# A change to a kernel

A Trainium2 kernel in raw Bass. Each change is traced through the code before it is run; then its result is given, and at the end why.

## The inputs

From the reference program:

~~~python
D_MODEL = 1024
BATCH = 1
SEQ = 512
DEPTH = 1
HEAD_DIM = 64
N_HEADS_A = 4
N_HEADS_C = 4
N_HEADS_D = 4
CONV_CH = 4 * HEAD_DIM
CONV_K = 3
MIX_WIDTH = (N_HEADS_A + N_HEADS_C + N_HEADS_D) * HEAD_DIM + CONV_CH
N_GROUPS = MIX_WIDTH // HEAD_DIM
BLOCK = 128
CMP_LEN = 32
CMP_STRIDE = 16
CMP_HIDDEN = 256
SEL_BLOCK = 64
N_SELECT = 16
NSA_WINDOW = 512
N_NSA_BRANCH = 3
DILATED_CONFIGS = ((128, 1), (512, 4), (2048, 16))
D_FF = -(-(8 * D_MODEL) // (3 * 256)) * 256
A_COLS = N_HEADS_A * HEAD_DIM + 6 * HEAD_DIM + N_NSA_BRANCH * N_HEADS_A
IN_COLS = A_COLS + 3 * CONV_CH + 3 * N_HEADS_C * HEAD_DIM + 3 * N_HEADS_D * HEAD_DIM
NEG_INF = -1e30
FORCE_SCORE = 1e6
RMS_EPS = 1e-6
DEPTH_2 = 4
N_MIXERS = 4
N_A = (DEPTH_2 + 3) // 4
N_B = (DEPTH_2 + 2) // 4
N_C = (DEPTH_2 + 1) // 4
N_D = DEPTH_2 // 4
A_HEADS = 4
A_DV = D_MODEL // A_HEADS
A_DK = A_DV // 2
A_CHUNK = 64
A_IN = 2 * A_HEADS * A_DK + 2 * A_HEADS * A_DV + 2 * A_HEADS
B_HEAD_DIM = 64
B_WINDOW = 128
def setup_inputs(seed=0):
    out = dict(first_inputs(seed))
    for name, value in second_inputs(seed + 1).items():
        if name != "x":
            out[name + "_2"] = value
    return out
def setup_inputs(seed=0):
    import zlib
    import numpy as np
    out = dict(_drawn_inputs(seed))
    spreads = {}
    factors = {'g_q_nsa': 8.0,
     'g_k_cmp': 8.0,
     'g_k_slc': 8.0,
     'g_k_win': 8.0,
     'pe_k_cmp': 6.171,
     'g_q_dil': 8.0,
     'g_k_dil': 6.82,
     'g_out': 3.294,
     'g_ffn': 4.542,
     'ada_b_2': 5.364,
     'mlstm_norm_2': 64.0,
     'swa_sinks_2': 8.0,
     'hgrn_lower_bounds_2': 5.836,
     'hgrn_norm_2': 8.0,
     'diff_norm_2': 31.824}
    for name, (base, spread) in spreads.items():
        noise = np.random.default_rng([zlib.crc32(name.encode()), seed]).standard_normal(out[name].shape)
        drawn = base * np.exp(spread * noise) if base else spread * noise
        out[name] = jnp.asarray(drawn.astype(out[name].dtype))
    for name, factor in factors.items():
        out[name] = (out[name] * factor).astype(out[name].dtype)
    return out
~~~

## The kernel

This version passes the check below. Parts that the changes do not touch are left out, as marked.

~~~python
from collections import namedtuple
from contextlib import ExitStack, contextmanager
import numpy as np
import concourse.bass as bass
import concourse.mybir as mybir
F32 = mybir.dt.float32
F32R = mybir.dt.float32r
I32 = mybir.dt.int32
ACT = mybir.ActivationFunctionType
ALU = mybir.AluOpType
AX_X = mybir.AxisListType.X
P = 128
S = 512
D = 1024
DT = D // P
HD = 64
FF = 2816
FT = FF // P
TT = S // P
SLOT = 8 * P
RING = 4
LEAD = 4
EARLY = 3
ADA_RING = 2
CMP_LEN, CMP_STRIDE = 32, 16
NCMP = (S - CMP_LEN) // CMP_STRIDE + 1
NSA_HEADS = 4
NEG = -1e30
BIG = 3e38
ALPHA = 8 ** 0.25
LAYERS = 4
PARTS = ["first", 0, 1, 2, 3]
LAM_INIT = [0.8 - 0.6 * float(np.exp(-0.3 * i)) for i in range(LAYERS)]
ROPE_THETA = 500000.0
SCALE = HD ** -0.5
SLOPES = [2.0 ** -(i + 1) for i in range(8)]
SLOPES_A, SLOPES_D = SLOPES[0::2], SLOPES[1::2]
W_IN_COLS = np.cumsum([0, 256, 64, 64, 64, 64, 64, 64, 12, 256, 256, 256, 256, 256, 256, 256, 256, 256])
(C_QA, C_KC, C_VC, C_KS, C_VS, C_KW, C_VW, C_GT, C_CB, C_CC, C_CU,
 C_QC, C_KCC, C_VCC, C_QD, C_KD, C_VD) = (int(v) for v in W_IN_COLS[:-1])
FIRST_TILES = ([C_QA, C_QA + P, C_CB, C_CB + P, C_QC, C_QC + P, C_QD, C_QD + P, C_KC, C_KS, C_KW,
                C_CC, C_CC + P, C_CU, C_CU + P, C_KCC, C_KCC + P, C_KD, C_KD + P])
FIRST_VALUES = [C_VCC, C_VCC + P, C_VD, C_VD + P]
MLSTM_TILES = [c for h in range(4) for c in (h * P, 512 + h * P)]
MLSTM_VALUES = [1024 + j * P for j in range(8)]
SWA_ORDER = [8, 0, 1, 2, 3, 4, 5, 6, 7]
SWA_TILES = [j * P for j in SWA_ORDER]
SWA_VALUES = [9 * P]
HGRN_TILES = [j * P for j in range(16)]
HGRN_VALUES = [2048 + j * P for j in range(8)]
DIFF_ORDER = [*range(8, 16), *range(8)]
DIFF_TILES = [j * P for j in DIFF_ORDER]
DIFF_VALUES = [2048 + j * P for j in range(8)]
VALUES_AND_BLOCKS = "bbvbbbvbbbvv"
TILE_ORDER = {1: SWA_ORDER, 3: DIFF_ORDER}
ROPE_PARTNER = [*range(8, 16), *range(8), *range(16, 32)]
IN_PROJ = {"first": (FIRST_TILES, FIRST_VALUES), 0: (MLSTM_TILES, MLSTM_VALUES), 1: (SWA_TILES, SWA_VALUES),
# ... lines 58 to 64 stand in the diff
    counted = {}
    for step in HG_STEPS:
        for hd, lv in step:
            if lv in levels:
                counted[hd, lv] = len(counted) + 1
    return counted
def hg_tiles(level):
    apart = max(HG_WIDTH[level], 32) if level > 5 else 0
# ... lines 73 to 81 stand in the diff
NORM_SUMS = {"first": 7, 0: 2, 3: 0}
NORM_COLS = {"in": 2 * TT, "first": 2 * TT, 0: TT, 2: TT, 3: TT}
NORM_EARLY = {"in": 4, "first": 7, 0: 3, 2: 6, 3: 6}
NORM_SPREAD = {"first": (2, 4), 0: (4, 5), 2: (4, 5), 3: (4, 5)}
COLS = {}
def _columns():
    at = 0
    for name, width in [("g_mix", 8), ("g_ffn", 8), ("g_out", 8), ("g_q_nsa", 1), ("g_k_slc", 1), ("g_k_win", 1),
                        ("g_k_cmp", 1), ("g_q_dil", 1), ("g_k_dil", 1), ("conv_w", 6), ("pe", 32), ("gate_w", 96),
                        ("b_gate", 12), ("w2", 256), ("ada_b", 192), ("ln_g", 64), ("ln_b", 64),
                        ("mlstm_gw", 64), ("mlstm_b", 2), ("mlstm_norm", 8), ("sinks", 16), ("lower", 32),
                        ("hgrn_norm", 8), ("diff_norm", 1), ("diff_lambda", 256)]:
        COLS[name] = (at, width)
        at += width
    return at
NCOLS = _columns()
KEPT = {"ident": 128, "ones": 128, "block64": 128, "eps6": 1, "tiny": 1, "eps6_32": 1, "eps5": 1}
LAYER_CONST = 1024
BIG_CONST = 3 * S
def constants():
    p, f = np.arange(P)[:, None], np.arange(P)[None, :]
    u = np.arange(S)[None, :]
    ident = (p == f).astype(np.float32)
    kept = np.concatenate([ident, np.ones((P, P)), (p // HD == f // HD) / HD, np.full((P, 1), 1e-6),
                           np.full((P, 1), 1e-19), np.full((P, 1), 32 * 32 * 1e-6), np.full((P, 1), 1e-5)], 1).astype(np.float32)
    dist = p + (S - P) - u
    causal = np.where(dist >= 0, 0.0, NEG)
    mult = (dist <= 128).astype(int) + (dist % 4 == 0) + (dist % 16 == 0)
    logmult = np.where((dist >= 0) & (mult > 0), np.log(np.maximum(mult, 1)) / SCALE, NEG)
    big = np.concatenate([dist, causal, logmult], 1).astype(np.float32)
    layer = np.zeros((5, P, LAYER_CONST), np.float32)
    t = np.arange(TT)[:, None] * P
    dc = (p[:, :, None] + t[None]) - (np.arange(NCMP) * CMP_STRIDE + CMP_LEN - 1)[None, None, :]
    dc = dc.reshape(P, TT * NCMP)
    layer[0, :, 0:124] = dc
    layer[0, :, 124:248] = dc >= 0
    layer[0, :, 248:372] = np.where(dc >= 0, 0.0, NEG)
    layer[0, :, 384:512] = p >= f
    layer[0, :, 512:640] = p < f
    layer[0, :, 640:768] = np.where(p < f, 0.0, NEG)
    layer[0, :, 768:896] = (p % 32 == 16 * (f // HD))
    layer[1, :, 768:896] = layer[4, :, 768:896] = layer[3, :, 896:] = (p % 32 == 0)
    for h in range(4):
        layer[1, h, h * P:(h + 1) * P] = 1.0
    layer[1, :, 512:640] = np.where(p <= f, 0.0, -NEG)
    inv = np.zeros((P, 1), np.float32)
    for b in (0, HD):
        for j in range(16):
            inv[b + j, 0] = np.float32(-1.0 if j < 8 else 1.0) * np.float32(ROPE_THETA) ** np.float32(-(j % 8) * 2.0 / 16)
    band = (P + p) - np.arange(2 * P)[None, :]
    for at in (2, 4):
        layer[at, :, 128:129] = inv
    layer[2, :, 256:512] = np.where((band >= 0) & (band < 128), 0.0, NEG)
    row, late = p % 32, f[:, 0:32]
    layer[3, :, 0:32] = row == late
    for lv in range(1, 6):
        b = 1 << (lv - 1)
        layer[3, :, lv * 32:(lv + 1) * 32] = (row // (2 * b) == late // (2 * b)) & (row % (2 * b) < b) & (late % (2 * b) >= b)
    layer[4, :, 256:768] = causal
    return kept, big, layer
PARTS_SPLIT = 3 * DT + FT
def mix_steps(part):
# ... lines 144 to 166 left out
def stream_length(parts):
    n = 0
    for part in parts:
        tiles, values = IN_PROJ[part]
        n += len(tiles) + len(values) + n_gates(part) + (8 if part == "first" else 0) + DT + 2 * FT + 3 * DT
    return n
def program(nc, xT, wstream, ada, cond, cols, kept, bigc, layerc, pos, yT, parts):
    slots_total = stream_length(parts)
    ctx = ExitStack()
    with ctx:
        base = 16512
        top = [0]
        def place(name, shape, dt, at=None):
# ... lines 180 to 197 left out
        kp = place("kept", [P, sum(KEPT.values())], F32)
# ... lines 199 to 220 left out
        for name, at, more in (("first", s1, h_at + 5 * S), ("late", big + 13312, big + 13312 + 3104)):
# ... lines 222 to 270 left out
        bank = [ctx.enter_context(nc.psum_tensor(f"bank{b}", [P, S], F32)) for b in range(8)]
# ... lines 272 to 316 left out
        names = ["const_loaded", "layer_const_loaded", "pos_loaded", "hi_done", "lo_done", "slot_used", "lin_free", "value_done",
# ... lines 318 to 322 left out
                 "gate_out", "blk_ready", "blk_hi_done", "blk_lo_done", "cmp_raw", "cmp_turned", "cmp_hidden", "cmp_act", "cmp_mm", "cmp_sq",
# ... lines 324 to 334 left out
        def job(q, k, width, bias_ap, values, sink=None, off=0, new_sink=False):
            return dict(q=q, k=k, w=width, bias=bias_ap, v=values, sink=sink, off=off, new_sink=new_sink)
# ... lines 337 to 438 left out
        def _(sp):
# ... lines 440 to 494 left out
            for at, part in enumerate(parts):
                tiles, values = IN_PROJ[part]
# ... lines 497 to 500 left out
                load_slots(len(tiles) + len(values) + n_gates(part))
# ... lines 502 to 513 left out
        def _(pool):
# ... lines 515 to 527 left out
            def hgrn():
                pool.wait_ge(sm.hg_ready, 1)
                for s, step in enumerate(HG_STEPS):
# ... lines 531 to 539 left out
                    if s in HG_LOW:
                        low(n["slot"])
                        n.add(slot=1)
            def input_low(tile, scaled, chunks=range(DT)):
                for c in chunks:
# ... lines 545 to 578 left out
            for at, part in enumerate(parts):
                tiles, values = IN_PROJ[part]
                inputs = len(tiles) + len(values) + n_gates(part) + (8 if part == "first" else 0)
# ... lines 582 to 613 left out
                if part == 2:
                    low_to(first_slot + len(tiles) + len(values) + LEAD)
# ... lines 616 to 624 left out
        def _(pe):
# ... lines 626 to 636 left out
            def m_tile(k, mt, i, step, mt_step, hi, lo, chunks, parts_from=None):
# ... lines 638 to 640 left out
                for s, m in enumerate(chunks):
                    if parts_from is not None:
                        pe.wait_ge(sm.part_lo, parts_from + c0 + m)
                    slot_products(k + s, i, step,
                                  [(bank[mt % 4][:, 0:hi.shape[2]], c, hi[:, c0 + c, :], lo[:, c0 + c, :])
                                   for c in range(m)], s == 0, s == len(chunks) - 1)
# ... lines 647 to 652 left out
            def linear(tiles, hi, lo, chunks, after_second=None):
                k, mt, per = n["slot"], n["mt"], len(chunks)
                done = 0
                if mt < 4:
                    for q in range(4):
                        m_tile(k + q * per, mt + q, 0, 0, 0, hi, lo, chunks)
# ... lines 659 to 662 left out
                if count:
                    with loop(pe, count) as i:
                        for q in range(4):
                            m_tile(k + (done + q) * per, mt + done + q, i, 4 * per, 4, hi, lo, chunks)
                for q in range(done + 4 * count, tiles):
                    m_tile(k + q * per, mt + q, 0, 0, 0, hi, lo, chunks)
# ... lines 669 to 732 left out
            def residual_tiles(done, hi, lo, chunks, sums, parts_from=None):
                k, mt, per = n["slot"], n["mt"], len(chunks)
                summed = 0
                for q in range(done, DT + 1):
                    if q < DT:
                        m_tile(k + (q - done) * per, mt + q - done, 0, 0, 0, hi, lo, chunks,
# ... lines 739 to 1019 left out
            def stick_breaking():
# ... lines 1021 to 1036 left out
                def values(hd):
                    e, b = hd % 2, HD * (hd % 2)
                    wait(pe, sm.st_out, hd - 1)
                    pe.wait_ge(sm.st_attn, hd + 1)
                    for j in range(TT):
                        op = mm(bank[6 + e][b:b + HD, j * P:S], first_v[:, j, hd * HD:(hd + 1) * HD],
                                st_z[e][:, SO[j]:SO[j] + CW[j]], start=j == 0, stop=j == TT - 1)
                    op.then_inc(sm.st_pv, 1)
# ... lines 1045 to 1052 left out
                values(0)
                scores(3)
                values(1)
                suffixes(2)
                suffixes(3)
                values(2)
                values(3)
# ... lines 1060 to 1067 left out
            def gate_piece(g, out, chunks):
                k = n["slot"] + g
                if chunks[0] == 0:
                    wait(pe, sm.gate_kept, n["gate"] + g)
                    pe.wait_ge(sm.lo_done, k + 1)
                r = k % RING
                for c in chunks:
                    mm(out, w_hi[r][:, c, :], h_hi[:, c, :], start=c == 0, stop=False)
                    mm(out, w_hi[r][:, c, :], h_lo[:, c, :], start=False, stop=False)
                    op = mm(out, w_lo[r][:, c, :], h_hi[:, c, :], start=False, stop=c == DT - 1)
                if chunks[-1] == DT - 1:
                    op.then_inc(sm.slot_used, 1)
# ... lines 1080 to 1083 left out
                        for at, row in ((0, 4), (16, 6)):
                            op = turn(bank[4][:, at + 4 * t:at + 4 * t + 4], ml_r[0:4, row, t * P:(t + 1) * P],
                                      ident[0:4, 0:4])
                    op.then_inc(sm.ml_turn, 1)
            score_at = [bank[1][:, 0:512], bank[3][:, 0:384], bank[4][:, 0:256], bank[3][:, 384:512]]
            def mlstm():
                items = out_norms(0)
                pe.wait_ge(sm.ml_w, 1)
                def scores(hd):
                    q, k = proj[:, 2 * hd, :], proj[:, 2 * hd + 1, :]
                    wait(pe, sm.ml_a, hd)
                    mm(bank[0][:, :], lc[0:4, hd * P:(hd + 1) * P], ml_r[0:4, 5, :], start=True, stop=True)
                    for j in range(TT):
                        op = mm(score_at[j], k[:, j * P:(j + 1) * P], q[:, j * P:S], start=True, stop=True)
                    op.then_inc(sm.ml_spread, 1)
                scores(0)
                for g in range(2):
                    gate_piece(g, bank[5][:, :], range(DT))
                for hd in range(4):
                    a = ml_a[hd % 2]
                    if hd < 3:
                        scores(hd + 1)
                    pe.wait_ge(sm.ml_a, hd + 1)
                    if hd == 3:
                        pe.wait_ge(sm.ml_ms, 1)
                    for t in range(TT):
                        for j in range(t + 1):
                            at = CO[j] + (t - j) * P
                            op = mm(ml_den[:, 4 * hd + t:4 * hd + t + 1], a[:, at:at + P], one, start=j == 0, stop=j == t)
                    op.then_inc(sm.ml_den, 1)
                    if hd == 3:
                        pe.wait_ge(sm.gate_kept, n["gate"] + 8)
                        for t in range(2):
                            out_spread(0, items, t)
                    wait(pe, sm.ml_out, 2 * hd)
                    for e in range(2):
                        for j in range(TT):
                            op = mm(bank[6 + e][:, j * P:S], ml_v[:, j, hd * 256 + e * P:hd * 256 + (e + 1) * P],
                                    a[:, CO[j]:CO[j] + CW[j]], start=j == 0, stop=j == TT - 1)
                        op.then_inc(sm.ml_num, 1)
                    if hd < 3:
                        gate_piece(2 * hd + 2, bank[5][:, :], range(DT))
                        if hd == 2:
                            pe.wait_ge(sm.ml_dd, 1)
                        group_sum(0, items, hd)
                        gate_piece(2 * hd + 3, bank[5][:, :], range(DT))
                n.add(slot=8, gate=8)
            def hgrn():
                def values(hd):
                    pe.wait_ge(sm.hg_unpacked, hd + 1)
                    pe.wait_ge(sm.hg_diag, HG_DIAG[hd, 7])
                    pe.wait_ge(sm.hg_wide, 2 * hd + 2)
                    wait(pe, sm.hg_out, hd - 1)
                    wait(pe, sm.g_kept, hd - 1)
                    for j in range(TT):
                        op = mm(bank[6 + hd % 2][:, j * P:S], hg_v[:, j, hd * P:(hd + 1) * P],
                                hg_p[hd % 2][:, j, 0:CW[j]], start=j == 0, stop=j == TT - 1)
                    op.then_inc(sm.hg_pv, 1)
                items = out_norms(2)
                pe.wait_ge(sm.hg_ready, 1)
                for s, step in enumerate(HG_STEPS):
                    if s - 1 in HG_SQUARE:
                        group_sum(2, items, HG_SQUARE[s - 1])
# ... lines 1147 to 1157 stand in the diff
                        if lv >= 2:
                            pe.wait_ge(sm.hg_early, HG_K[hd, lv])
                        if lv == 9:
                            wait(pe, sm.hg_wide, 2 * hd)
                            for j in range(2):
                                op = mm(bank[2][:, j * 256:(j + 1) * 256], kk[:, j * P:(j + 1) * P], qq[:, 256:S],
                                        start=True, stop=True)
                        elif lv == 8:
                            wait(pe, sm.hg_wide, 2 * hd - 1)
                            for j in (0, 2):
                                op = mm(bank[0][:, j * 64:j * 64 + P], kk[:, j * P:(j + 1) * P],
                                        qq[:, (j + 1) * P:(j + 2) * P], start=True, stop=True)
                        else:
                            m = HG_SLOT[hd, lv]
                            if m > 3:
                                user = HG_USER[m - 3]
                                if user in HG_PUT:
                                    pe.wait_ge(sm.hg_put, HG_PUT[user])
                                else:
                                    pe.wait_ge(sm.hg_diag, HG_DIAG[user])
                            for early, late, width in hg_tiles(lv):
                                row, at = early % P, late if lv > 5 else early // P * 32
                                op = mm(bank[3 + m % 3][row:row + width, at:at + width], kk[:, early:early + width],
                                        qq[:, late:late + width], start=True, stop=True)
                        op.then_inc(sm.hg_mm, 1)
                n.add(slot=8, gate=8)
                values(7)
                for t in range(2):
                    out_spread(2, items, t)
            def ffn(sums):
                early_tiles()
                linear(2 * FT - EARLY, h_hi, h_lo, [8])
                residual_tiles(0, hid_hi, hid_lo, [8, 8, 6], sums, parts_from=n["part"])
                n.add(part=FT)
            pe.wait_ge(sm.const_loaded, 48)
            for at, part in enumerate(parts):
                tiles, values = IN_PROJ[part]
                n.add(lc=2 if part == "first" else 1)
                if part == "first":
                    first_tile()
                    first_gates()
                    root_spread()
                    turn(bank[7][:, 0:P], rt[0][:, 0:P], ident).then_inc(sm.rms_turned, 1)
                    linear(len(tiles) - 1, h_hi, h_lo, [8], gate_turns)
                else:
                    early_tiles()
                    if part == 0:
                        mlstm_gates()
                    linear(len(tiles) - EARLY, h_hi, h_lo, [8])
                if part == "first":
                    first_values()
                else:
                    value_tiles(len(values), mlstm_rows if part == 0 else None)
                pe.wait_ge(sm.layer_const_loaded, 16 * n["lc"])
                pe.wait_ge(sm.lin_free, n["mt"])
                if part == "first":
                    first_mixer()
                elif part == 0:
                    mlstm()
                elif part == 1:
                    idle_products(6, 2)
                    pe.wait_ge(sm.mix_ready, n["mix"] + 1)
                    attention(swa_units(), AT["late"], side=(6,), dense=6)
# ... lines 1221 to 1237 left out
        def _(act):
# ... lines 1239 to 1407 left out
            def first_projections():
# ... lines 1409 to 1411 left out
                fn(gates, gates, ACT.Sigmoid).then_inc(sm.gate_out, 1)
# ... lines 1413 to 1472 left out
                    elif step == 14:
                        act.wait_ge(sm.att_out, 3 * TT)
                        group_squares("first", items, 6)
                    elif step == 17:
                        group_root("first", items, 0)
                attention(dil_units(), AT["first"], between)
            def rope_tables():
                n.add(rt=1)
                for f in range(2):
                    act.wait_ge(sm.rope_ang, 2 * n["rt"] - 1 + f)
                    fn(rope_cs[:, 1 - f, :], rope_cs[:, 1 - f, :], ACT.Sin).then_inc(sm.rope_ready, 1)
            def gate_evicted(g, at, out, function):
                act.wait_ge(sm.slot_used, n["slot"] + 1)
                fn(at, out, function).then_inc(sm.gate_kept, 1)
                split_ahead(1)
            def mlstm_gates():
                split_ahead(8)
                act.wait_ge(sm.ml_pre, 1)
                link(fn(ml_r[0:4, 2, :], ml_r[0:4, 1, :], ACT.Abs))
                link(fn(ml_r[0:4, 2, :], ml_r[0:4, 2, :], ACT.Exp, scale=-1.0))
                fn(ml_r[0:4, 2, :], ml_r[0:4, 2, :], ACT.Ln, bias=1.0).then_inc(sm.ml_log, 1)
                split_ahead(2)
                act.wait_ge(sm.ml_pre, 2)
                fn(ml_r[0:4, 6, :], ml_r[0:4, 2, :], ACT.Exp, scale=-1.0).then_inc(sm.ml_rows, 1)
                split_ahead(4)
                split_ahead(2)
            def mlstm():
                items = out_norms(0)
                act.wait_ge(sm.ml_w, 1)
                for hd in range(4):
                    act.wait_ge(sm.ml_diag, hd + 1)
                    for j in range(TT - 1):
                        fn(ml_e[:, CO[j] + P:CO[j] + CW[j]], bank[0][:, (j + 1) * P:S], ACT.Exp, scale=-1.0,
                           bias=ml_w[:, 4 * j + hd:4 * j + hd + 1])
                    for j in range(TT):
                        op = fn(ml_e[:, CO[j]:CO[j] + P], ml_d[:, j * P:(j + 1) * P], ACT.Exp, scale=-1.0,
                                bias=ml_w[:, 4 * j + hd:4 * j + hd + 1])
                    op.then_inc(sm.ml_exp, 1)
                    if hd:
                        act.wait_ge(sm.ml_out, 2 * hd)
                        group_squares(0, items, hd - 1)
                    gate_evicted(2 * hd, proj[:, 8 + 2 * hd, :], bank[5][:, :], ACT.Sigmoid)
                    gate_evicted(2 * hd + 1, proj[:, 9 + 2 * hd, :], bank[5][:, :], ACT.Sigmoid)
                n.add(gate=8)
                group_root(0, items, 0)
            def hgrn_gates():
                mt = n["mt"]
                split_ahead(8)
                act.wait_ge(sm.hg_lb, 1)
                fn(lb_w[:, 0:32], lb_w[:, 0:32], ACT.Exp).then_inc(sm.hg_lbe, 1)
                split_ahead(6)
                for h0 in (0, 4):
                    for hd in range(h0, h0 + 4):
                        act.wait_ge(sm.lin_free, mt + 9 + hd)
                        fn(hg_k[:, hd, :], proj[:, 8 + hd, :], ACT.Sigmoid, scale=-1.0)
                        fn(proj[:, 8 + hd, :], proj[:, 8 + hd, :], ACT.Sigmoid).then_inc(sm.hg_sig, 1)
                    split_ahead(2)
                split_ahead(6)
            def hgrn():
                def gate_out(g):
                    act.wait_ge(sm.hg_late, HG_Q[g, 2])
                    act.wait_ge(sm.hg_early, HG_K[g, 2])
# ... lines 1535 to 1542 stand in the diff
                            act.wait_ge(sm.hg_late, HG_Q[hd + 1, 3])
                            act.wait_ge(sm.hg_early, HG_K[hd + 1, 3])
                        act.wait_ge(sm.hg_out, hd + 1)
                        group_squares(2, items, hd)
                    for hd, lv in step:
                        weights = hg_p[hd % 2]
                        if lv in (6, 7):
                            level = bank[3 + HG_SLOT[hd, lv] % 3][:, :].rearrange("p (t q) -> p t q", t=TT)
                            act.wait_ge(sm.hg_mm, HG_MM[hd, lv])
                            if lv == 6:
                                wait(act, sm.hg_pv, hd - 1)
                                fn(weights[0:32, :, 32:64], level[0:32, :, 32:64], ACT.Copy)
                                fn(weights[64:96, :, 96:128], level[64:96, :, 96:128], ACT.Copy).then_inc(sm.hg_diag, 1)
                                act.wait_ge(sm.hg_put, HG_PUT[hd, 5])
                                for row in range(0, P, 32):
                                    op = fn(weights[row:row + 32, :, row:row + 32], hg_w[hd % 2][row:row + 32, :, :], ACT.Copy)
                                op.then_inc(sm.hg_unpacked, 1)
                            else:
                                fn(weights[0:64, :, 64:128], level[0:64, :, 64:128], ACT.Copy).then_inc(sm.hg_diag, 1)
                        elif lv == 8:
                            act.wait_ge(sm.hg_mm, HG_MM[hd, lv])
                            fn(weights[:, 0, 128:256], bank[0][:, 0:128], ACT.Copy)
                            fn(weights[:, 2, 128:256], bank[0][:, 128:256], ACT.Copy).then_inc(sm.hg_wide, 1)
                        elif lv == 9:
                            act.wait_ge(sm.hg_mm, HG_MM[hd, lv])
                            fn(weights[:, 0, 256:512], bank[2][:, 0:256], ACT.Copy)
                            fn(weights[:, 1, 128:384], bank[2][:, 256:512], ACT.Copy).then_inc(sm.hg_wide, 1)
                gate_out(7)
                n.add(gate=8)
                group_root(2, items, 0)
            def ffn():
                k, mt, m0, p0 = n["slot"], n["mt"], n["m"], n["part"]
                def up(q, i):
                    wait(act, sm.part_lo, p0 + q - 1 + 4 * i)
                    act.wait_ge(sm.slot_used, k + 2 * q + 1 + 8 * i)
                    fn(sil[q % 2], bank[(mt + 2 * q) % 4][:, :], ACT.Silu).then_inc(sm.sil_done, 1)
                    split(k + 2 * q + LEAD, i, 8)
                    split(k + 2 * q + 1 + LEAD, i, 8)
                    act.wait_ge(sm.lin_free, mt + 2 * q + 2 + 8 * i)
                    act.wait_ge(sm.const_loaded, 48)
                    fn(hid_hi[:, q + 4 * i, :], sil[q % 2], ACT.Copy).then_inc(sm.part_hi, 1)
                with act.Fori(0, 5) as i:
                    for q in range(4):
                        up(q, i)
                for q in range(20, 22):
                    up(q, 0)
                n.add(slot=2 * FT, mt=2 * FT, part=FT)
            sil = [lc[:, r * S:(r + 1) * S] for r in range(2)]
            act.wait_ge(sm.const_loaded, 48)
            def first_input():
                def square(c):
                    wait(act, sm.n_sum, c - 1)
                    fn(sq[c % 2][:, :], x[:, c, :], ACT.Square).then_inc(sm.n_sq, 1)
                def scaled_high(c):
                    fn(h_hi[:, c, :], x[:, c, :], ACT.Identity, scale=col("g_mix", c)).then_inc(sm.part_hi, 1)
                for squares, slot, highs in (((0, 1), None, (0, 1)), ((2, 3), 0, (2,)), ((4,), None, (3,)), ((), 1, (4,)),
                                             ((5,), None, (5, 6, 7)), ((), 2, ()), ((6, 7), 3, ())):
                    for c in squares:
                        square(c)
                    if slot == 3:
                        fn(act_spare, ones[:, 0:1], ACT.Sqrt)
                    if slot is not None:
                        split(slot)
                    for c in highs:
                        scaled_high(c)
                n.add(sq=DT, part=DT)
                act.wait_ge(sm.n_sum, DT)
                fn(rt[0][:, 0:P], bank[6][:, 0:P], ACT.Sqrt, bias=eps6_32, scale=32 * 32 / D).then_inc(sm.n_root, 1)
            for at, part in enumerate(parts):
                tiles, values = IN_PROJ[part]
                n.add(lc=2 if part == "first" else 1)
                if part == "first":
                    first_input()
                if part == "first":
                    cond_silu()
                if part == "first":
                    first_projections()
                elif part == 0:
                    mlstm_gates()
                elif part == 2:
                    hgrn_gates()
                elif part == 3:
                    split_ahead(12)
                    act.wait_ge(sm.lam_in, 1)
                    fn(lam_w[:, 2:4], lam_w[:, 0:2], ACT.Exp).then_inc(sm.lam_exp, 1)
                    split_ahead(len(tiles) + len(values) - 12)
                else:
                    split_ahead(len(tiles) + len(values))
                n.add(mt=len(tiles) + len(values))
                if part in ("first", 1):
                    fn(act_spare, ones[:, 0:1], ACT.Exp)
                act.wait_ge(sm.lin_free, n["mt"])
                act.wait_ge(sm.layer_const_loaded, 16 * n["lc"])
                if part == "first":
# ... lines 1637 to 1683 left out
        def _(dve):
# ... lines 1685 to 1766 left out
            def keep(tiles, values, between=lambda t: None, order=None, row=None):
# ... lines 1768 to 1775 left out
                if len(values) == 1:
                    v.tensor_copy(swa_v.rearrange("p t g d -> p (t g d)"), tile_done(1)[:, :]).then_inc(sm.lin_free, 1)
                else:
                    for t, out in enumerate(values):
# ... lines 1780 to 1995 left out
            def first_values():
# ... lines 1997 to 2014 left out
                dve.wait_ge(sm.gate_out, 1)
# ... lines 2016 to 2043 left out
            def stick_breaking():
# ... lines 2045 to 2060 left out
                def output(hd):
                    dve.wait_ge(sm.st_pv, hd + 1)
                    b = HD * (hd % 2)
                    v.tensor_copy(half(4 + hd // 2, hd), bank[6 + hd % 2][b:b + HD, :]).then_inc(sm.st_out, 1)
# ... lines 2065 to 2070 left out
                output(0)
                scaled(2)
                keep(2)
                output(1)
# ... lines 2075 to 2078 left out
                output(2)
                output(3)
# ... lines 2081 to 2142 left out
            def mlstm():
# ... lines 2144 to 2156 left out
                def output(hd):
                    for e in range(2):
                        dve.wait_ge(sm.ml_num, 2 * hd + e + 1)
                        v.tensor_copy(proj[:, 2 * hd + e, :], bank[6 + e][:, :]).then_inc(sm.ml_out, 1)
# ... lines 2161 to 2176 left out
                def before(t):
                    if t == 1:
                        sizes(1)
                        output(3)
# ... lines 2181 to 2185 left out
                for hd in range(3):
                    diagonal(hd + 1)
                    output(hd)
# ... lines 2189 to 2201 left out
                                    col("lower", 0, 32).rearrange("p (l c) -> p l c", l=4),
                                    top.unsqueeze(1).to_broadcast([P, 4, 8]), ALU.subtract).then_inc(sm.hg_lb, 1)
                elif t == 12:
                    dve.wait_ge(sm.hg_lbe, 1)
                    link(v.tensor_reduce(top, e.rearrange("p (l c) -> p c l", l=4), AX_X, ALU.add))
                    v.tensor_tensor(lb, e[:, 8:16], e[:, 16:24], ALU.add)
                    v.tensor_tensor(one_lb, e[:, 0:8], e[:, 24:32], ALU.add)
                    link(v.reciprocal(top, top))
                    v.tensor_tensor(lb, lb, top, ALU.mult)
                    link(v.tensor_tensor(one_lb, one_lb, top, ALU.mult))
                elif t == 15:
                    for hd in range(8):
                        f = proj[:, 8 + hd, :]
                        dve.wait_ge(sm.hg_sig, hd + 1)
                        v.tensor_scalar(hg_k[:, hd, :], hg_k[:, hd, :], one_lb[:, hd:hd + 1], None, ALU.mult)
                        op = v.tensor_scalar(f, f, one_lb[:, hd:hd + 1], lb[:, hd:hd + 1], ALU.mult, ALU.add)
                    link(op)
                    for b in (2, 4, 8, 16):
                        pairs = hg_pow[b // 2].rearrange("p (n h) -> p n h", h=2)
                        link(v.tensor_tensor(hg_pow[b], pairs[:, :, 0], pairs[:, :, 1], ALU.mult))
                elif t == 19:
                    for weights in hg_p:
                        for j in range(TT):
                            v.memset(weights[:, j, 0:P], 0.0)
                    for packed in hg_w:
                        v.memset(packed[:, :, :], 0.0)
                    for b in (32, 64, 128):
                        pairs = hg_pow[b // 2].rearrange("p (n h) -> p n h", h=2)
                        op = v.tensor_tensor(hg_pow[b], pairs[:, :, 0], pairs[:, :, 1], ALU.mult)
                        if b < 128:
                            link(op)
                    op.then_inc(sm.hg_ready, 1)
                    dve.wait_ge(sm.hg_ready, 1)
            def hgrn():
                def late_update(hd, lv):
                    if lv == 0:
                        return
                    wait(dve, sm.hg_mm, HG_MM[hd, lv - 1])
                    if lv == 1:
                        late, factor = proj[:, hd, :], proj[:, 8 + hd, :]
                    else:
                        b = HG_WIDTH[lv - 1]
                        late, factor = halves(proj[:, hd, :], b)[1], hg_factor(hd, b, 0)
                        if lv == 9:
                            late, factor = late[:, 1:2, :], factor[:, 1:2, :]
                    v.tensor_tensor(late, late, factor, ALU.mult).then_inc(sm.hg_late, 1)
                def put(hd, lv):
                    if lv >= 6:
                        return
                    dve.wait_ge(sm.hg_mm, HG_MM[hd, lv])
                    wait(dve, sm.hg_put, HG_PUT[hd, lv] - 1)
                    if lv == 0:
                        wait(dve, sm.hg_unpacked, hd - 1)
                    mask = lc[:, lv * 32:(lv + 1) * 32]
                    v.copy_predicated(hg_w[hd % 2][:, :, :],
                                      mask.bitcast(I32).unsqueeze(1).to_broadcast([P, TT, 32]),
                                      bank[3 + HG_SLOT[hd, lv] % 3][:, 0:P].rearrange("p (t q) -> p t q", t=TT)
                                      ).then_inc(sm.hg_put, 1)
                def keep_sum(hd):
                    dve.wait_ge(sm.g_sum, n["gsum"] + hd + 1)
                    v.tensor_copy(norm_columns(2, hd, hd + 1), norm_sums(2, hd, hd + 1)).then_inc(sm.g_kept, 1)
                def output(hd):
# ... lines 2264 to 2276 stand in the diff
                keep_sum(6)
                group_inverse(2, items, 0)
                output(7)
                n.add(slot=8)
                group_norm(items, 0, NORM_SPREAD[2])
                group_norms(2, items, lambda t: keep_sum(7) if t == 3 else None)
            def lambdas():
                a = col("diff_lambda", 0, 256).rearrange("p (l d) -> p l d", l=4)
                prod = small[:, 0:128].rearrange("p (l d) -> p l d", l=2)
                link(v.tensor_tensor(prod, a[:, 0:4:2, :], a[:, 1:4:2, :], ALU.mult))
                v.tensor_reduce(lam_w[:, 0:2], prod, AX_X, ALU.add).then_inc(sm.lam_in, 1)
                v.tensor_scalar(lam_w[:, 5:6], col("diff_norm"), 1.0 - LAM_INIT[3], None, ALU.mult)
            def lambda_out():
                dve.wait_ge(sm.lam_exp, 1)
                link(v.tensor_tensor(lam, lam_w[:, 3:4], lam_w[:, 2:3], ALU.subtract))
                link(v.tensor_scalar(lam, lam, -LAM_INIT[3], None, ALU.add))
            def ffn(ahead, layer):
                k, mt, p0, s0, a0, cg = n["slot"], n["mt"], n["part"], n["sil"], n["ada"], n["cg"]
                def ada_slot(a, kc, i):
                    dve.wait_ge(ada_loaded[a % ADA_RING], 16 * (a // ADA_RING + 1) + 64 * i)
                    w = ada_raw[a % ADA_RING][:, :]
                    v.tensor_tensor_reduce(w, w, cond_row[:, :], 1.0, 0.0, ALU.mult, ALU.add,
                                           ada_part[:, kc:kc + 1]).then_inc(sm.ada_used, 1)
                def ada_out(g, i):
                    dve.wait_ge(sm.ada_used, a0 + 8 * g + 8 + 8 * i)
                    v.tensor_tensor(mod[ahead % 2][:, bass.ds(8 * g + 8 * i, 8)], ada_part[:, :],
                                    co[:, bass.ds(COLS["ada_b"][0] + 48 * ahead + 8 * g + 8 * i, 8)],
                                    ALU.add).then_inc(sm.ada_mod, 1)
                    dve.wait_ge(sm.ada_mod, cg + g + 1 + i)
                def up(q, i):
                    dve.wait_ge(sm.sil_done, s0 + q + 1 + 4 * i)
                    dve.wait_ge(sm.slot_used, k + 2 * q + 2 + 8 * i)
                    v.tensor_tensor(sil[q % 2], bank[(mt + 2 * q + 1) % 4][:, :], sil[q % 2],
                                    ALU.mult).then_inc(sm.lin_free, 2)
                    dve.wait_ge(sm.part_hi, p0 + q + 1 + 4 * i)
                    v.tensor_tensor(hid_lo[:, q + 4 * i, :], sil[q % 2], hid_hi[:, q + 4 * i, :].bitcast(F32),
                                    ALU.subtract).then_inc(sm.part_lo, 1)
                if ahead is not None:
                    n.add(cond=1)
                    dve.wait_ge(sm.cond_done, n["cond"])
                with dve.Fori(0, 5) as i:
                    for q in range(4):
                        if ahead is not None:
                            ada_slot(a0 + 2 * q, 2 * q, i)
                            ada_slot(a0 + 2 * q + 1, 2 * q + 1, i)
                        up(q, i)
                    if ahead is not None:
                        ada_out(0, i)
                for q in range(20, 22):
                    if ahead is not None:
                        for kc in range(4 * (q - 20), 4 * (q - 20) + 4):
                            ada_slot(a0 + 40 + kc, kc, 0)
                    up(q, 0)
                if ahead is not None:
                    ada_out(5, 0)
                    n.add(ada=48, cg=6)
                    dve.wait_ge(sm.ada_mod, n["cg"])
                    more = mod[ahead % 2][:, :].rearrange("p (s k) -> p s k", s=2)[:, :, 8:24]
                    link(v.tensor_scalar(more, more, 1.0, None, ALU.add))
                n.add(slot=2 * FT, mt=2 * FT, part=FT, sil=FT)
            sil = [lc[:, r * S:(r + 1) * S] for r in range(2)]
            dve.wait_ge(sm.const_loaded, 48)
# ... lines 2339 to 2346 left out
            for at, part in enumerate(parts):
                tiles, values = IN_PROJ[part]
# ... lines 2349 to 2409 left out
def weight_stream(a, parts):
    out = []
    every = [j * P for j in range(DT)]
    for part in parts:
# ... lines 2414 to 2420 left out
        tiles, values = IN_PROJ[part]
        out += slot_rows(w_in, tiles)
        kinds = {"v": slot_rows(w_in, values) if len(values) < TT else []}
        if len(values) >= TT:
            for g in range(0, len(values), TT):
                w = np.concatenate([w_in[:, c:c + P] for c in values[g:g + TT]], 1)
# ... lines 2427 to 2491 left out
~~~

## The check

Each version is built for the chip and then run in the instruction-level simulator with its race detector on. The run must end, and the outputs must be finite and agree with the reference within bounds. A version can fail by a data race, a semaphore race, a deadlock, NaN or inf, wrong values, a read of memory that it has not written, or a refusal by the build. The simulator fills memory that was never written with NaN and refuses most reads of bytes that still belong to an earlier tile.

## Change 1, to the kernel above

~~~diff
--- before.py
+++ after.py
@@ -58,7 +58,7 @@
            2: (HGRN_TILES, HGRN_VALUES), 3: (DIFF_TILES, DIFF_VALUES)}
 GATE_TILES = {0: [2048 + j * P for j in range(8)], 2: [3072 + j * P for j in range(8)]}
 HG_WIDTH = [0, 1, 2, 4, 8, 16, 32, 64, 128, 256]
-HG_APART = 5
+HG_APART = 4
 HG_STEPS = [[(hd, s - HG_APART * hd) for hd in range(8) if 0 <= s - HG_APART * hd < len(HG_WIDTH)]
             for s in range(HG_APART * 7 + len(HG_WIDTH))]
 def hg_count(levels):
@@ -73,9 +73,10 @@
     width = apart or 32
     return [(at, at + apart, width) for at in range(0, S, 2 * width if apart else width)]
 HG_GATE_AT = [HG_APART * (g + g // 4) + 1 for g in range(8)]
-HG_GATE = {HG_GATE_AT[g] + q: (g, (2 * q, 2 * q + 1)) for g in range(8) for q in range(4)}
-HG_LOW = [HG_GATE_AT[g] + 6 for g in range(7)]
-HG_SQUARE = {HG_APART * (hd + 2) + 3: hd for hd in range(7)}
+HG_GATE = {HG_GATE_AT[g] + q: (g, tuple(range(3 * q, min(3 * q + 3, DT)))) for g in range(8) for q in range(3)}
+HG_LOW = [HG_GATE_AT[g] + 5 for g in range(7)]
+HG_VALUES = {HG_APART * hd + 11: hd for hd in range(7)}
+HG_SQUARE = {s + 1: hd for s, hd in HG_VALUES.items()}
 HG_MM, HG_Q, HG_K, HG_SLOT = (hg_count(levels) for levels in (range(10), range(1, 10), range(2, 10), range(8)))
 HG_PUT, HG_DIAG = hg_count(range(6)), hg_count((6, 7))
 HG_USER = {m: which for which, m in HG_SLOT.items()}
@@ -1147,11 +1148,14 @@
                     g, chunks = HG_GATE.get(s, (0, ()))
                     if chunks:
                         gate_piece(g, bank[1][:, :], chunks[0:1])
-                    if s % HG_APART == 0 and s >= 2 * HG_APART:
-                        values(s // HG_APART - 2)
+                    if s in HG_VALUES:
+                        values(HG_VALUES[s])
                     for place_of, (hd, lv) in enumerate(step):
-                        if chunks and place_of == len(step) - 1:
-                            gate_piece(g, bank[1][:, :], chunks[1:2])
+                        if place_of:
+                            rest = chunks[1:] if place_of == len(step) - 1 else chunks[1:2]
+                            chunks = chunks[:1] + chunks[1 + len(rest):]
+                            if rest:
+                                gate_piece(g, bank[1][:, :], rest)
                         kk, qq = hg_k[:, hd, :], proj[:, hd, :]
                         if lv >= 1:
                             pe.wait_ge(sm.hg_late, HG_Q[hd, lv])
@@ -1535,8 +1539,8 @@
                     gate_evicted(g, hg_gate_at[g], bank[1][:, :], ACT.Silu)
                 items = out_norms(2)
                 for s, step in enumerate(HG_STEPS):
-                    if s - 4 in HG_GATE_AT:
-                        gate_out(HG_GATE_AT.index(s - 4))
+                    if s - 3 in HG_GATE_AT:
+                        gate_out(HG_GATE_AT.index(s - 3))
                     if s in HG_SQUARE:
                         hd = HG_SQUARE[s]
                         if hd in (0, 2):
@@ -2264,13 +2268,13 @@
                     dve.wait_ge(sm.hg_pv, hd + 1)
                     v.tensor_copy(proj[:, hd, :], bank[6 + hd % 2][:, :]).then_inc(sm.hg_out, 1)
                 for s, step in enumerate(HG_STEPS):
-                    for at in range(2):
+                    for at in range(3):
                         if at < len(step):
                             late_update(*step[at])
                         if s and at < len(HG_STEPS[s - 1]):
                             put(*HG_STEPS[s - 1][at])
-                    if s % HG_APART == 1 and s > 2 * HG_APART:
-                        output(s // HG_APART - 2)
+                    if s - 1 in HG_VALUES:
+                        output(HG_VALUES[s - 1])
                     if s - 2 in HG_SQUARE:
                         keep_sum(HG_SQUARE[s - 2])
                 items = out_norms(2)
~~~

### Trace

**Step 1. The hunks.**
- `HG_APART` goes 5 → 4. It drives `HG_STEPS`, `HG_GATE_AT` and, through `hg_count`, every step count (`HG_MM`, `HG_Q`, `HG_K`, `HG_SLOT`, `HG_PUT`, `HG_DIAG`).
- `HG_GATE` now spreads a gate over 3 steps with up to 3 chunks each, where it was 4 steps of 2. `HG_LOW` moves to start + 5. `HG_VALUES` is new, and `HG_SQUARE` follows it by one step.
- PE loop: `values` is placed by `HG_VALUES`, and the remaining gate chunks (bank 1, `slot_used`) are issued under `if place_of:`.
- ACT: `gate_out` comes at start + 3 (`slot_used`, `gate_kept`, bank 1).
- DVE: `range(3)` replaces `range(2)`, and `output` (banks 6 and 7, `hg_out`) comes one step after `HG_VALUES`.

**Step 2. The steps by hand.** The length is 4*7 + 10 = 38, so s = 0..37.
- s = 0, 1, 2, 3: only hd 0, since hd 1 would need s - 4 >= 0. Length 1 each.
- s = 4: [(0,4),(1,0)]. s = 5: [(0,5),(1,1)].
- s = 8: [(0,8),(1,4),(2,0)]. s = 9: [(0,9),(1,5),(2,1)]. s = 10: [(1,6),(2,2)].
- s = 33: [(6,9),(7,5)]. s = 34: [(7,6)], since hd 6 would be level 10. s = 35: [(7,7)]. s = 36 and 37: hd 7 alone.

The length is never above 3. On DVE, is anything of a previous step missed with `range(3)`? At s = 10, the previous step has length 3, and `if s and at < len(HG_STEPS[s - 1])` takes at = 2. All puts and updates are covered.

**Step 3. The gate tables.** `HG_GATE_AT` = 4*(g + g//4) + 1 = 1, 5, 9, 13, 21, 25, 29, 33. For q = 0, 1, 2 the chunks are (0,1,2), (3,4,5), (6,7). Gate 0 takes s = 1, 2, 3, gate 1 takes s = 5, 6, 7, and gate 7 takes s = 33, 34, 35. No keys overlap. `HG_LOW` = 6, 10, 14, 18, 26, 30, 34, and `gate_out` runs at s = 4, 8, 12, 16, 24, 28, 32, 36.

**Step 4. The PE chunk loop, middle trip.** s = 9, gate 2, chunks (0,1,2), length 3. Before the items, `gate_piece(g, bank[1][:, :], chunks[0:1])` does chunk 0. At place 1, which is not last, rest = (1,), and chunks becomes (0,) + (2,) = (0,2). At place 2, which is last, rest = (2,). All three are issued. At s = 10 the length is 2: chunk 3 first, then at place 1 rest = (4,5). At s = 11, step [(1,7),(2,3)], chunk 6 is followed by (7,), where `chunks[-1] == DT - 1` holds and `op.then_inc(sm.slot_used, 1)` fires. A gate on steps of at least two items is complete.

**Step 5. First trips.** Does a step with one item issue its rest? At s = 1, g = 0, chunks (0,1,2), chunk 0 is issued. The item loop has only `place_of` = 0, so `if place_of:` is false. Chunks 1 and 2 are never issued. The replaced line tested `place_of == len(step) - 1`, which is true at 0 for length 1, so it did issue the second chunk there. After the loop nothing picks the rest up: the next line of the outer body is the next s.
- s = 2: chunk 3 issued, 4 and 5 dropped.
- s = 3: chunk 6 issued as `chunks[0:1]` = (6,), and chunk 7 dropped.

Gate 0 is thus chunks 0, 3 and 6 only. None of those calls has `chunks[-1] == DT - 1`, so `slot_used` is not incremented for gate 0, and no product carries `stop` true.

**Step 6. Who needs that increment.** ACT at s = 4: 4 - 3 = 1 is in `HG_GATE_AT`, so `gate_out(0)` runs. It waits `hg_late` for (0,2) and `hg_early` for (0,2), both belonging to head 0's early steps. Then `gate_evicted` does `act.wait_ge(sm.slot_used, n["slot"] + 1)` with the slot count of gate 0. Could another slot meet it? The value layers before this have already been counted. Within `hgrn` on PE, `slot_used` is incremented only by `gate_piece`, since the score and value products do not touch it. `group_sum` is not printed, but its first call is at s - 1 = 12, long after. The next possible increment is gate 1's chunk 7, at s = 7.

**Step 7. Can PE reach s = 7?** At s = 5, gate 1, chunks[0:1] = (0,), so `if chunks[0] == 0` gives `wait(pe, sm.gate_kept, n["gate"] + g)` with g = 1, that is one eviction of this part. `gate_kept` for it comes only from `gate_evicted(0)` on ACT, `fn(at, out, function).then_inc(sm.gate_kept, 1)`, which sits behind the missing `slot_used`. ACT waits for PE, and PE waits for ACT. Is a different ACT increment of `gate_kept` available? The count `n["gate"]` is advanced by 8 per gated part, matching the eight evictions of `mlstm`, so nothing spare is printed. The cycle closes.

**Step 8. Is anything met sooner?** Before s = 5 PE handles levels 0..4 of head 0 and level 0 of head 1. Tile reuse of banks 3..5 is guarded by `HG_USER[m - 3]` with `hg_put` counts drawn from the same `HG_STEPS` order, and DVE puts in that order. s = 4 makes (1,0) slot 6, whose user is slot 3, (0,2), with its put already required. DVE writes `hg_w[1]` for (1,0) with `wait(dve, sm.hg_unpacked, hd - 1)` = 0, and that buffer is fresh after the memset. Bank 1 is not read by ACT before the missing wait, so the unfinished accumulation is never consumed. The Pool lines are partly left out; their `low` at s = 6 comes later than the hang.

**Step 9. Last trip and the other moves.** Gate 7 has the same gap: s = 33 has length 2 and is full, but s = 34 and 35 have length 1, dropping chunks 4, 5 and 7. `values(0)` at s = 11 waits `HG_DIAG[0,7]` (level 7 at s = 7) and `hg_wide` 2 (level 9 at s = 9), both already issued by PE. `output(0)` at s = 12 and the squares at s = 12 wait on `hg_pv` and `hg_out` from earlier places. These moves show no fault of their own.

**Step 10. Weighing.** The deciding fault is independent of timing: in the part with `hgrn`, gate 0 never posts `slot_used`, ACT stays at the wait in `gate_evicted`, and PE stays at `gate_kept` for gate 1. The wrong gate sums would matter only if the run went on, which it cannot. The forecast is a deadlock.

Verdict before the run: it deadlocks (chance of passing: 2 in 100).

### Result

The version deadlocked.

~~~text
DeadlockException: Deadlock detected!
simulate(): machine quiescent with 19 timeline(s) still parked — deadlock:
  core 0 I-16727: parked on SemWait { wait: SyncWait { sync_type: semaphore, id: 105, ant_name: Some("slot_used"), wait_mode: sem_ge_imm, wait_value: Some(318), wait_reg: None }, receive_overhead_ns: 8 }
  core 0 I-20713: parked on SemWait { wait: SyncWait { sync_type: semaphore, id: 213, ant_name: Some("hg_mm"), wait_mode: sem_ge_imm, wait_value: Some(7), wait_reg: None }, receive_overhead_ns: 7 }
  core 0 I-22566: parked on SemWait { wait: SyncWait { sync_type: semaphore, id: 104, ant_name: Some("lo_done"), wait_mode: sem_ge_reg, wait_value: None, wait_reg: Some("SP_tmp_1263") }, receive_overhead_ns: 0 }
  core 0 I-2302: parked on SemWait { wait: SyncWait { sync_type: semaphore, id: 213, ant_name: Some("hg_mm"), wait_mode: sem_ge_imm, wait_value: Some(7), wait_reg: None }, receive_overhead_ns: 35 }
[cut]
~~~

## Trying a fix

Steps 5 to 7 found it: `slot_used` 318 is likely gate 0's missing increment. `hg_mm` 7 is `HG_MM[0, 5]`, so PE stopped in s = 5. Steps with one item must issue their rest. Also, gate 7, now evicted at s = 36, must lose its call after the loop.

~~~diff
--- before.py
+++ after.py
@@ -1152,5 +1152,5 @@
                         values(HG_VALUES[s])
                     for place_of, (hd, lv) in enumerate(step):
-                        if place_of:
+                        if place_of or len(step) == 1:
                             rest = chunks[1:] if place_of == len(step) - 1 else chunks[1:2]
                             chunks = chunks[:1] + chunks[1 + len(rest):]
@@ -1572,5 +1572,4 @@
                             fn(weights[:, 0, 256:512], bank[2][:, 0:256], ACT.Copy)
                             fn(weights[:, 1, 128:384], bank[2][:, 256:512], ACT.Copy).then_inc(sm.hg_wide, 1)
-                gate_out(7)
                 n.add(gate=8)
                 group_root(2, items, 0)
~~~

With one item, `rest` is `chunks[1:]`, so gates 0 and 7 become complete. `HG_GATE_AT[7] + 3` is 36 and `HG_STEPS` has 38 entries, so the loop makes all eight evictions; the old 45 lay just past its loop. Counts of values, sums and outputs also close. The remaining risk is a buffer shared in left-out lines, whose release might depend on the old spacing of the heads; the printed waits make this less likely. Chance of passing: 77 in 100.

The patched version passed the check.

The pass confirms that the two edits together are enough, and that the left-out lines held no release tied to the old spacing that the check could find. It does not show what either edit does alone, since neither was run by itself. Reading 318 as gate 0's wait stays likely, as it rests on left-out counts. The patch cures the fault and keeps the spacing of 4 and the gates of three steps. The pass settles nothing about the chip.

## Why change 1 failed

The deciding rule comes from the code: every chunk of a gate must be issued, and the one that ends at `DT - 1` carries `slot_used`. Before the change, `place_of == len(step) - 1` held at place 0 of a single-item step, so the second chunk went out there too.

The second rule is one eviction for each gate. With `HG_APART = 5` the trailing `gate_out(7)` was the eighth, because 41 + 4 = 45 lay past steps 0 to 44; with 4 it became a ninth. The failing run stopped before that call, so its messages do not show what a ninth eviction does.

A chip would hang on the first fault too, because the waits form a cycle in the program; the Trainium skill's page "Debugging Trainium Hangs" names unsatisfiable semaphore waits as a cause.

The trace in hindsight. The forecast was right. Step 5 decided it, and steps 6 and 7 followed it to the cycle; the printed `hg_mm` wait for 7 agrees with PE stopping at step 5 of the schedule.

Step 9 is false in "These moves show no fault of their own": `gate_out` at start + 3 puts gate 7 at 36, inside the 38 steps, while the trailing `gate_out(7)` remains, giving nine calls. Step 3 had already listed 36. The patched version lacks the trailing call.

Step 7 is false in "nothing spare is printed" for the same reason, though the ninth eviction comes after the loop and cannot free PE at s = 5.

Step 8 left part of the Pool code unseen, and step 6 did not see `group_sum`. The deadlock shows that nothing unseen supplied the missing increment.

To carry over. When a change to a schedule's spacing alters how many items each step holds, run the shortest steps at both ends and check that every chunk, above all the one carrying the increment, is still issued. Check also that a call kept after the loop is not now made inside it.
